# A change to a kernel

A Trainium2 kernel in raw Bass. Each change is traced through the code before it is run; then its result is given, and at the end why.

## The inputs

From the reference program:

~~~python
D_MODEL = 1024
BATCH = 1
SEQ = 256
DEPTH = 1
N_BRANCH = 4
BRANCH_WIDTH = 512
EPS = 1e-6
Q_BLOCK = 128
GM_GROUPS = 4
GM_CHUNK = 128
GM_GROUP_DIM = BRANCH_WIDTH // GM_GROUPS
DSA_HEADS = 4
DSA_HEAD_DIM = BRANCH_WIDTH // DSA_HEADS
DSA_LATENT = 128
IDX_HEADS = 4
IDX_DIM = 64
TOPK_MAX = 256
CONV_WIDTH = 3
FOX_HEADS = 4
FOX_HEAD_DIM = BRANCH_WIDTH // FOX_HEADS
W = BRANCH_WIDTH
IN_SPLITS = (
    W, W, W,
    W, DSA_LATENT, IDX_HEADS * IDX_DIM, IDX_DIM, IDX_HEADS, W,
    W, W, W, W,
    W, W, W, FOX_HEADS, W,
    N_BRANCH * D_MODEL,
)
IN_WIDTH = sum(IN_SPLITS)
N_META = 16
CHUNK = 64
META_PAD = (-N_META) % CHUNK
N_FGROUPS = 4
FGROUP_DIM = 128
F_WIDTH = N_FGROUPS * FGROUP_DIM
N_HEADS = 8
HEAD_DK = 128
HEAD_DV = 128
QK_WIDTH = N_HEADS * HEAD_DK
V_WIDTH = N_HEADS * HEAD_DV
QKV_WIDTH = 2 * QK_WIDTH + V_WIDTH
CONV_K = 5
SPLIT_SIZES = (F_WIDTH, QKV_WIDTH, V_WIDTH, 4 * N_HEADS, D_MODEL, D_MODEL)
IN_WIDTH_2 = sum(SPLIT_SIZES)
N_GROUPS = 8
def setup_inputs(seed=0):
    out = dict(first_inputs(seed))
    for name, value in second_inputs(seed + 1).items():
        if name != "x":
            out[name + "_2"] = value
    return out
def setup_inputs(seed=0):
    import zlib
    import numpy as np
    out = dict(_drawn_inputs(seed))
    spreads = {}
    factors = {'gm_ln_g': 3.941,
     'gm_ln_b': 8.0,
     'dsa_kv_g': 5.136,
     'fox_b_f': 2.703,
     'out_norm_g_2': 3.178,
     'b_router_group_2': 7.25,
     'b_router_expert_2': 7.294}
    for name, (base, spread) in spreads.items():
        noise = np.random.default_rng([zlib.crc32(name.encode()), seed]).standard_normal(out[name].shape)
        drawn = base * np.exp(spread * noise) if base else spread * noise
        out[name] = jnp.asarray(drawn.astype(out[name].dtype))
    for name, factor in factors.items():
        out[name] = (out[name] * factor).astype(out[name].dtype)
    return out
~~~

## The kernel

This version passes the check below. Parts that the changes do not touch are left out, as marked.

~~~python
from contextlib import ExitStack
import numpy as np
import concourse.bass as bass
from concourse import mybir
D = 1024
SEQ = 256
P = 128
KD = D // P
TT = SEQ // P
META = 16
LEN = SEQ + META
W1 = 512
# ... lines 13 to 16 left out
EPS = 1e-6
# ... lines 18 to 20 left out
SLOTS = 4
BLOCK = 4096
# ... lines 23 to 27 left out
COLS, _at = {}, 0
for _n, _w in (("norm_g", KD), ("final_g", KD), ("conv_w", 3 * CW), ("kv_g", 1), ("b_f", 1), ("norm1_g", KD),
               ("norm2_g", KD), ("last_g", KD), ("conv5", 5 * 24), ("out_g", 1)):
    COLS[_n] = (_at, _at + _w)
    _at += _w
N_COLS = _at
# ... lines 34 to 40 left out
        self.b, self.n, self.bank, self.order = b, n, bank, order
# ... lines 42 to 51 left out
def build(nc, A):
# ... lines 53 to 55 left out
    with ctx:
        sems = {}
        def sem(name):
            if name not in sems:
                sems[name] = ctx.enter_context(nc.semaphore(name))
            return sems[name]
        RING, ARENA = SLOTS * BLOCK, 36824
        with nc.sbuf_tensor("weights", [P, RING], f32) as weights, nc.sbuf_tensor("arena", [P, ARENA], f32) as arena:
# ... lines 64 to 70 left out
        def rounded(at, cols):
            assert at % 8 == 0
            name = f"{at}_{cols}"
            with nc.sbuf_tensor(f"below_{name}", [P, at], f32), nc.sbuf_tensor(f"rounded_{name}", [P, cols], f32r) as x:
                pass
            return x[:, :]
# ... lines 77 to 83 left out
        res = place(KD * LEN).rearrange("p (k t) -> p k t", k=KD)
        cols = place(N_COLS)
        consts_at = top[0]
        ident = place(P)
        ones = place(P)
# ... lines 89 to 91 left out
        tri = place(4 * P)
        top[0] = layer_base = -(-top[0] // 8) * 8
        def col(name, j=0):
            a = COLS[name][0]
            return cols[:, a + j:a + j + 1]
        stat_at = [0]
        def stat(n):
            a = stat_at[0]
            stat_at[0] += n
            assert stat_at[0] <= 256
            return stats[:, a:a + n]
        banks = [ctx.enter_context(nc.psum_tensor(f"bank{b}", [P, 512], f32)) for b in range(8)]
        full = [sem(f"bank{b}_full") for b in range(8)]
        free = [sem(f"bank{b}_free") for b in range(8)]
        fills, uses, turn, readers = {}, [0] * 8, {}, {}
        def fill(name, pool, block=None):
# ... lines 108 to 111 left out
            if block is not None:
                readers[block] = fills[name]
        def quarter(q):
            return slice(q % 2 * QUARTER, (q % 2 + 1) * QUARTER)
        WHOLE_SLOT = (0, 1, 0, 1, 0, 1, 0, 1, 2, 3, 0, 1)
        def whole_in(i):
# ... lines 118 to 123 stand in the diff
        GATE = {n: 14 + 3 * i for i, n in enumerate(ORDER)}
        WB = {n: 16 + 3 * i for i, n in enumerate(ORDER)}
        WO = 26
        FIN, K0, K1, V0, V1, GF, WF, Q0, Q1, ZB, GD, WD, WO2 = 28, 29, 30, 31, 32, 33, 35, 36, 37, 38, 40, 42, 44
# ... lines 128 to 132 left out
        h1_hi, h1_hi_r = chunked(both(KD * SEQ), KD)
# ... lines 134 to 154 left out
        gates_at = top[0]
# ... lines 156 to 170 left out
        rms = g_(SEQ)
        rstd1, warm = stat(TT), olat.rearrange("p h t -> p (h t)")[:, 0:512]
# ... lines 173 to 175 left out
        merged, merged_lo_r = chunked(both(KD * SEQ), KD)
        top[0] = layer_base
        hn, hn_hi_r = chunked(both(KD * LEN), KD)
# ... lines 179 to 186 left out
        hn_lo, hn_lo_r = chunked(both(KD * LEN), KD)
# ... lines 188 to 204 left out
        w_ab, w_ab_lo_r = chunked(both(KD * 32), KD)
        w_ab_hi, w_ab_hi_r = chunked(both(KD * 32), KD)
        rms2 = place(LEN)
# ... lines 208 to 215 left out
        f_T = f_T_f.rearrange("p (g t) -> p g t", g=4)
# ... lines 217 to 239 left out
        o_rn = [arena[:, zone + i * SEQ:zone + (i + 1) * SEQ] for i in range(2)]
        row_of = stat(7)
# ... lines 242 to 248 stand in the diff
        KEYS_AT = {key: i + 1 for i, key in enumerate("f00 f01 b10 b11 f10 f11".split())}
        VALUES_AT = {key: i + 1 for i, key in enumerate("b00 b01 f00 f01 b10 b11 f10 f11".split())}
        LE, GE = 0, 1
        amask = lambda m: tri[:, m * P:(m + 1) * P]
# ... lines 253 to 258 left out
        def four_of(bank, n=P, rows=P, heads=4):
# ... lines 260 to 299 left out
        r_rms, r_exp2, spare = stat(TT), stat(TT), stat(2)
# ... lines 301 to 317 left out
        def two(bank):
            return bank[:, :].rearrange("p (j t) -> p j t", j=2)
        @block.tensor
        def _(pe):
            def begin(name, pool=WK, block=None):
                fill(name, pool, block)
                f = fills[name]
                if f.n > 0:
                    pe.wait_ge(free[f.b], f.n)
                return f
            def end(f, last):
                last.then_inc(full[f.b], 1)
# ... lines 330 to 337 left out
            def project_T(names, b, x, n, stride=W1, kk=KD, per=2, pool=PJ, ready=None, column=0):
                cols, had = stride // 2, None
                for i, name in enumerate(names):
                    half, at = divmod(column + i * per * P, cols)
                    if half != had:
                        w, had = halved(b, half), half
                    f = begin(name, pool, 2 * b + half)
                    for j in range(per):
                        for k in range(kk):
                            if ready and i == j == 0:
                                signal, value = ready(k)
                                pe.wait_ge(sem(signal), value)
                            c = k * cols + at + j * P
                            last = matmul3(f.bank[:, j * n:(j + 1) * n], [m[:, c:c + P] for m in w],
                                           [m[:, k, :] for m in x], k == 0, k == kk - 1)
                    end(f, last)
# ... lines 354 to 364 left out
            def column_sums(name, src, n, done=0):
                f = begin(name)
                for k in range(KD):
                    pe.wait_ge(sem("squares"), done + k // 2 + 1)
                    last = nc.tensor.matmul(f.bank[:, 0:n], ones, src[:, k, :], start=k == 0, stop=k == KD - 1)
                end(f, last)
            def warm_up(bank, n):
                for _ in range(n):
                    nc.tensor.matmul(bank[:, :], warm[:, 0:P], warm, start=True, stop=True)
            def token_sums(name, src):
                f = begin(name)
                for t in range(TT):
                    for j in range(KD // 2):
                        if t == 0:
                            pe.wait_ge(sem("sq_pairs"), j + 2)
# ... lines 380 to 387 stand in the diff
                end(f, last)
            sq = h1_lo
            pe.wait_ge(sem("sq_pairs"), 1)
# ... lines 391 to 399 stand in the diff
            rows_of = lambda k, t=0, n=SEQ: [m[:, k, t * P:t * P + n] for m in h1]
            ff_, fk, fc = begin("f", WK, 0), begin("ki", PJ, 0), begin("c", WK, 0)
            last = {}
            for k in range(KD):
                pe.wait_ge(sem("normed"), k + 1)
# ... lines 405 to 519 left out
            for n in ORDER:
                for half in range(2):
                    project_T([f"g{n}{2 * half + j}" for j in range(2)], GATE[n] + half, h1, SEQ)
                pe.wait_ge(sem(f"y{n}"), 2)
# ... lines 524 to 537 stand in the diff
                    last = matmul3(f.bank[0:n, t * 32:(t + 1) * 32], [m[:, k, a:a + n] for m in hn_all],
                                   (w_ab_hi_r[:, k, :], w_ab_lo_r[:, k, :]), k == 0, k == KD - 1)
            end(f, last)
            project_T([f"k{h}" for h in range(4)], K0, hn_all, LEN, per=1)
            for g in range(4):
                pe.wait_ge(sem("f_T"), g + 1)
# ... lines 544 to 595 left out
            def to_tokens(kind, half, src, ready):
                pe.wait_ge(sem(f"{kind}_done"), ready)
# ... lines 598 to 911 left out
            def router_part(j):
                pe.wait_ge(sem("h2"), 2 * j + 2)
                for t, f in enumerate(logits_of):
                    for k in (2 * j, 2 * j + 1):
                        last = nc.tensor.matmul(f.bank[:, 0:72], m_T[:, k, t * P:(t + 1) * P], w_router[:, k, :],
                                                start=k == 0, stop=k == KD - 1)
# ... lines 918 to 924 stand in the diff
                                                start=k == 0, stop=k == KD - 1)
# ... lines 926 to 956 left out
            with pe.Fori(0, count) as p:
                with pe.Fori(0, N_GROUPS // 2) as pair:
                  for u in range(2):
# ... lines 960 to 976 left out
                    if u == 1:
                        pe.wait_ge(sem("odd_in"), 64 * (p * (N_GROUPS // 2) + pair) + 64)
# ... lines 979 to 998 left out
                    for i, b in enumerate((0, 1, 2, 7)):
                        for j in range(2):
                            c = (2 * i + j) * P
                            last = nc.tensor.matmul(banks[b][:, j * SEQ:(j + 1) * SEQ], yb[:, c:c + P], pick_T, start=True, stop=True)
                        last.then_inc(sem("scattered"), 1)
                read_count(pe, count)
# ... lines 1005 to 1015 stand in the diff
            last.then_inc(sem("ssq5"), 1)
        @block.scalar
        def _(act):
            halves = [0]
            def lead(n):
                for _ in range(n):
# ... lines 1022 to 1026 left out
                    for q in (2 * h, 2 * h + 1):
                        act.wait_ge(sem(f"slot{q % RAW}_in"), 16 * (q // RAW + 1))
                        nc.scalar.activation(w_hi[h % SPLIT][:, quarter(q)], raw[q % RAW], ACT.Copy).then_inc(sem("w_hi"), 1)
            def lead_for(name):
                while halves[0] < N_HALVES and readers[halves[0] - SPLIT].order < fills[name].order:
                    lead(1)
            def got(name):
                f = fills[name]
                lead_for(name)
                act.wait_ge(full[f.b], f.n + 1)
                return f
            chain = [0]
            def link(ins):
                chain[0] += 1
                ins.then_inc(sem("act_chain"), 1)
                act.wait_ge(sem("act_chain"), chain[0])
# ... lines 1043 to 1047 left out
            def quarter_hi(q):
                act.wait_ge(sem(f"slot{q % RAW}_in"), 16 * (q // RAW + 1))
                nc.scalar.activation(w_hi[q // 2][:, quarter(q)], raw[q % RAW], ACT.Copy).then_inc(sem("w_hi"), 1)
            def norm_hi(j):
                act.wait_ge(sem("h_rows"), j + 1)
                nc.scalar.activation(h1_hi_r[:, 2 * j:2 * j + 2, :], two(banks[H_BANKS[j]]), ACT.Copy).then_inc(sem("h_hi"), 1)
            sq = h1_lo
            act.wait_ge(sem("sq_pairs"), 1)
            nc.scalar.activation(nmax["f"][:, 0:1], warm[:, 0:1], ACT.Sqrt)
# ... lines 1057 to 1062 stand in the diff
            norm_hi(0)
            quarter_hi(2)
            norm_hi(1)
# ... lines 1066 to 1072 stand in the diff
                last = nc.scalar.activation(gates[:, t, 0:P], f.bank[:, t * SEQ:t * SEQ + P], ACT.Square,
                                            accum_out=css[:, t:t + 1])
            last.then_inc(sem("css"), 1)
            f = got("f")
# ... lines 1077 to 1083 stand in the diff
            link(nc.scalar.activation(ff[0:NH, 1, :], ff[0:NH, 1, :], ACT.Exp, scale=-1.0))
            nc.scalar.activation(ff[0:NH, 1, :], ff[0:NH, 1, :], ACT.Ln, bias=1.0).then_inc(sem("ln_f"), 1)
            evacuate("dq0", dq[:, 0:2, :], "dq", scale=P ** -0.5)
            evacuate("dq1", dq[:, 2:4, :], "dq", scale=P ** -0.5)
            for n, (t, odd) in enumerate(((0, 0), (0, 1), (1, 0), (1, 1))):
                f = got(f"dots{n}")
                dst = (relu0, relu1)[t][:, odd::2, :]
# ... lines 1091 to 1103 left out
            def exps(a, ts=range(TT)):
                for t in ts:
# ... lines 1106 to 1108 left out
                                                    bias=nmax[a][:, t * NH + h:t * NH + h + 1],
                                                    accum_out=psum[a][:, t * NH + h:t * NH + h + 1])
# ... lines 1111 to 1117 stand in the diff
            evacuate("dz0", y[3][:, 0:2, :], "dz", func=ACT.Silu)
# ... lines 1119 to 1128 left out
            for i, n in enumerate(ORDER):
                for j in range(4):
                    if i > 0:
                        lead_for(f"br{ORDER[i - 1]}{j}")
# ... lines 1133 to 1155 stand in the diff
            for p, t in regions:
                link(nc.scalar.activation(gx[p, t], gl[p, t], ACT.Abs))
                link(nc.scalar.activation(gx[p, t], gx[p, t], ACT.Exp, scale=-1.0))
# ... lines 1159 to 1188 left out
            def tokens(kind, half):
                dst, small = (k_tok, k_meta) if kind == "k" else (v_tok, v_meta)
# ... lines 1191 to 1247 left out
            def late_values(l):
                act.wait_ge(sem("new_v"), VALUES_AT[l.key])
                for i, h in enumerate(l.hs):
                    last = nc.scalar.activation(late_v[l.n][:, i, :], new_v[l.n][:, i, :], ACT.Copy,
                                                scale=krem[:, l.tile, l.j + h:l.j + h + 1])
# ... lines 1253 to 1346 left out
            for j in range(4):
                act.wait_ge(sem("h2"), 2 * j + 1)
                nc.scalar.activation(o_sq[:, 2 * j:2 * j + 2, :], res[:, 2 * j:2 * j + 2, META:], ACT.Square).then_inc(sem("squares"), 1)
            nc.scalar.activation(spare[:, 0:1], ones[:, 0:1], ACT.Sqrt)
            act.wait_ge(sem("variance"), 6)
            nc.scalar.activation(r_rms, r_rms, ACT.Sqrt).then_inc(sem("deviation"), 1)
# ... lines 1353 to 1369 left out
            with act.Fori(0, count) as p:
                with act.Fori(0, N_GROUPS // 2) as pair:
                  for u in range(2):
# ... lines 1373 to 1375 left out
                    nc.scalar.activation(xg[:, 0:4, :].rearrange("p k s -> p (k s)"), banks[0][:, :], ACT.Copy).then_inc(sem("xg"), 1)
                    act.wait_ge(sem("gate_up"), it + 1)
                    act.wait_ge(sem("hid"), it + 1)
                    nc.scalar.activation(act_g, banks[3][:, 0:FE], ACT.Silu).then_inc(sem("silu"), 1)
                    act.wait_ge(sem("hid_turned"), it + 1)
                    nc.scalar.activation(hid_T.rearrange("p f s -> p (f s)"), banks[4][:, 0:2 * P], ACT.Copy).then_inc(sem("hid_T"), 1)
                    act.wait_ge(sem("down"), 2 * it + 3)
                    nc.scalar.activation(yb[:, 0:512], banks[5][:, :], ACT.Copy).then_inc(sem("yb"), 1)
                read_count(act, count)
            for j in range(4):
                act.wait_ge(sem("moe_done"), 1)
                nc.scalar.activation(o_sq5[:, 2 * j:2 * j + 2, :], res[:, 2 * j:2 * j + 2, META:], ACT.Square).then_inc(sem("squares"), 1)
# ... lines 1388 to 1394 stand in the diff
            def got(name):
                f = fills[name]
                dve.wait_ge(full[f.b], f.n + 1)
                return f
            chain = [0]
            def link(ins):
                chain[0] += 1
                ins.then_inc(sem("dve_chain"), 1)
                dve.wait_ge(sem("dve_chain"), chain[0])
# ... lines 1404 to 1409 left out
            sq = h1_lo
            def rms_rows(name, i, n):
                f = got(name)
                nc.vector.tensor_scalar(rms[:, 0:n], f.bank[:, 0:n], 1.0 / D, EPS, ALU.mult, ALU.add).then_inc(sem("variance"), 1)
                dve.wait_ge(sem("deviation"), i)
                link(nc.vector.reciprocal(rms[:, 0:n], rms[:, 0:n]))
                dve.sem_inc(free[f.b], 1)
            def split(x, hi, lo):
                link(nc.vector.tensor_copy(hi, x))
                link(nc.vector.tensor_tensor(lo, x, hi.bitcast(f32), ALU.subtract))
            def split_y(n, i):
                js = slice(2 * i, 2 * i + 2)
                split(y[n][:, js], y_hi[n][:, js], y_lo[n][:, js])
            nc.vector.memset(warm, 0.0).then_inc(sem("sq_pairs"), 1)
            for j in range(KD // 2):
                dve.wait_ge(sem("squares"), j + 1)
                nc.vector.tensor_tensor(sq[:, 2 * j, :], sq[:, 2 * j, :], sq[:, 2 * j + 1, :], ALU.add).then_inc(sem("sq_pairs"), 1)
            sums = got("ssq1")
            nc.vector.tensor_scalar(rstd1, sums.bank[:, 0:TT], 1.0 / D, EPS, ALU.mult, ALU.add).then_inc(sem("variance"), 1)
            dve.wait_ge(sem("deviation"), 1)
            nc.vector.reciprocal(rstd1, rstd1).then_inc(sem("rstd"), 1)
            dve.wait_ge(sem("cols_in"), 16)
            dve.wait_ge(sem("res_in"), 16)
            row_bank = got("rms_rows")
            def norm_rows(j):
# ... lines 1435 to 1437 left out
                last.then_inc(sem("h_rows"), 1)
            def norm_lo(j):
                dve.wait_ge(sem("h_hi"), j + 1)
                pair = slice(2 * j, 2 * j + 2)
                nc.vector.tensor_tensor(h1_lo_r[:, pair, :], two(banks[H_BANKS[j]]), h1_hi_r[:, pair, :].bitcast(f32),
                                        ALU.subtract).then_inc(sem("normed"), 2)
            norm_rows(0)
            norm_rows(1)
            for j in range(KD // 2):
                norm_lo(j)
# ... lines 1448 to 1455 stand in the diff
            dve.sem_inc(sem("variance"), 1)
# ... lines 1457 to 1463 stand in the diff
                dve.sem_inc(sem("cn"), 1)
# ... lines 1465 to 1527 left out
            for t in range(TT):
# ... lines 1529 to 1531 left out
                link(nc.vector.tensor_scalar(av[:, t, :], f.bank[:, :], mv[:, 2 * t:2 * t + 1], None, ALU.subtract))
                dve.sem_inc(free[f.b], 1)
# ... lines 1534 to 1540 stand in the diff
                nc.vector.tensor_tensor(av[:, t, :], av[:, t, :], ln_rows[:, W1:], ALU.add).then_inc(sem("av"), 1)
            evacuate("au0", cpad[:, 0:2, 0:SEQ])
# ... lines 1543 to 1592 left out
            for i, n in enumerate(ORDER):
                for j in range(4):
                    f = got(f"br{n}{j}")
                    dve.wait_ge(sem("gate"), 4 * i + j + 1)
                    m = merged[:, 2 * j:2 * j + 2, :]
# ... lines 1598 to 1632 stand in the diff
            ab = f.bank[:, 0:96].rearrange("p (t j) -> p t j", t=3)
# ... lines 1634 to 1964 left out
            sums = [got(f"ssq4{t}") for t in range(TT)]
            for t in range(TT):
                last = nc.vector.tensor_scalar(r_rms[:, t:t + 1], sums[t].bank[:, 0:1], 1.0 / D, EPS, ALU.mult, ALU.add)
            last.then_inc(sem("variance"), 1)
            dve.wait_ge(sem("deviation"), 6)
# ... lines 1970 to 2035 left out
            with dve.Fori(0, count) as p:
                with dve.Fori(0, N_GROUPS // 2) as pair:
                  for u in range(2):
# ... lines 2039 to 2052 left out
                    nc.vector.tensor_copy(xg[:, 4:8, :].rearrange("p k s -> p (k s)"), banks[1][:, :]).then_inc(sem("xg"), 1)
                    dve.wait_ge(sem("gathered"), 3 * it + 3)
                    nc.vector.tensor_copy(pick_T, banks[2][:, 0:SEQ]).then_inc(sem("pick_T"), 1)
                    dve.wait_ge(sem("silu"), it + 1)
                    nc.vector.tensor_tensor(hid, act_g, banks[3][:, FE:2 * FE], ALU.mult).then_inc(sem("hid"), 1)
                    dve.wait_ge(sem("down"), 2 * it + 4)
                    nc.vector.tensor_copy(yb[:, 512:D], banks[6][:, :]).then_inc(sem("yb"), 1)
                    for i, b in enumerate((0, 1, 2, 7)):
                        dve.wait_ge(sem("scattered"), 4 * it + i + 1)
                        x = res[:, 2 * i:2 * i + 2, META:]
                        nc.vector.tensor_tensor(x, x, two(banks[b]), ALU.add).then_inc(sem("added"), 1)
                read_count(dve, count)
                nc.vector.tensor_scalar(code, code, -float(CAP), None, ALU.add).then_inc(sem("code"), 1)
# ... lines 2066 to 2072 stand in the diff
            nc.vector.tensor_scalar(rstd5, banks[3][:, 0:TT], 1.0 / D, EPS, ALU.mult, ALU.add).then_inc(sem("variance"), 1)
            dve.wait_ge(sem("deviation"), 7)
            nc.vector.reciprocal(rstd5, rstd5).then_inc(sem("rstd"), 1)
            dve.wait_ge(sem("ssq5"), 2)
            for k in range(KD):
                nc.vector.scalar_tensor_tensor(out_T[:, k, :], res[:, k, META:], col("last_g", k), banks[4][:, 0:SEQ], ALU.mult,
                                               ALU.mult).then_inc(sem("final"), 1)
        @block.gpsimd
        def _(pool):
            def trail(hs):
                for q in range(2 * hs.start, 2 * hs.stop):
                    pool.wait_ge(sem("w_hi"), q + 1)
                    hi, lo = w_hi[q // 2 % SPLIT][:, quarter(q)], w_lo[q // 2 % SPLIT][:, quarter(q)]
                    nc.gpsimd.tensor_tensor(lo, raw[q % RAW], hi.bitcast(f32), ALU.subtract).then_inc(sem("w_lo"), 1)
# ... lines 2087 to 2103 left out
            for i, lanes, src in ((2, slice(0, 16), y1), (3, slice(0, 16), y1), (0, slice(16, 32), y2), (1, slice(16, 32), y2),
                                (3, slice(16, 32), y2)):
                nc.gpsimd.tensor_copy(system[q[i], lanes, q[i]], src[q[i], lanes, :]).then_inc(sem("blocks_p"), 1)
# ... lines 2107 to 2124 left out
        def _(sp):
            sp.dma_start(res, A["hcatT"]).then_inc(sem("res_in"), 16)
            sp.dma_start(arena[:, consts_at:consts_at + 4 * P], A["consts"]).then_inc(sem("consts_in"), 16)
            sp.dma_start(cols, A["cols"]).then_inc(sem("cols_in"), 16)
            for h in range(N_HALVES):
# ... lines 2130 to 2133 left out
                if h == 4:
# ... lines 2135 to 2137 left out
                    sp.dma_start(wuk, A["wuk"]).then_inc(sem("small_in"), 16)
                    sp.dma_start(wuv, A["wuv"]).then_inc(sem("small_in"), 16)
# ... lines 2140 to 2146 stand in the diff
                    sp.dma_start(tri[:, 0:4 * P], A["tri"]).then_inc(sem("second_in"), 16)
                    sp.dma_start(level_mask, A["level"]).then_inc(sem("second_in"), 16)
# ... lines 2149 to 2158 left out
            def load_gate_up(q, u, js=range(PER)):
                for j in js:
                    name = "odd_in" if u else f"slot{WHOLE_SLOT[N_BLOCKS - ZB + j]}_in"
                    src = A["gate_up"][q, j] if isinstance(q, int) else A["gate_up"][bass.ds(q, 1), j].rearrange("o p c -> (o p) c")
                    sp.dma_start(gate_up[u][j], src).then_inc(sem(name), 16)
            def load_down(q):
                for j in range(2):
                    src = A["down"][q, j] if isinstance(q, int) else A["down"][bass.ds(q, 1), j].rearrange("o p c -> (o p) c")
                    sp.dma_start(down[j], src).then_inc(sem("down_in"), 16)
# ... lines 2168 to 2197 left out
            with sp.Fori(1, n_passes * (N_GROUPS // 2) - 1) as pair:
                refill(pair)
# ... lines 2200 to 2206 stand in the diff
    f32 = np.float32
# ... lines 2208 to 2231 left out
def lay_out(I):
# ... lines 2233 to 2249 left out
    cols = [chunks(a) for a in (I["norm_g"], I["final_g"], I["conv_w"], I["dsa_kv_g"])] + [b_f]
# ... lines 2251 to 2281 left out
    got = result.results[0]["o"]
    return np.ascontiguousarray(got.transpose(2, 1, 0).reshape(1, SEQ, D))
~~~

## The check

Each version is built for the chip and then run in the instruction-level simulator with its race detector on. The run must end, and the outputs must be finite and agree with the reference within bounds. A version can fail by a data race, a semaphore race, a deadlock, NaN or inf, wrong values, a read of memory that it has not written, or a refusal by the build. The simulator fills memory that was never written with NaN and refuses most reads of bytes that still belong to an earlier tile. The race detector takes semaphore waits and drains, with what follows from them, as order. Queue order serves between TensorE's matmuls and transposes, except in the row-tile case below; on another engine it does not order a compute instruction's write after an earlier compute instruction's read, whatever the distance. It also counts as data races, when nothing orders them, two engines on one PSUM bank and 32-partition quadrant, reads included; two matmuls from different row tiles of one tiling mode into one bank and quadrant; and two Pool instructions in which different Q7 cores both read or both write the same 16 partitions, the cores being counted from each operand's start partition. A wait on an engine's compute instruction covers its earlier compute instructions. Most reads of SBUF or PSUM bytes last written under another tensor's name are refused, padding included.

## Change 1, to the kernel above

~~~diff
--- before.py
+++ after.py
@@ -118,6 +118,7 @@
             return 16 * (2 * N_HALVES // RAW + WHOLE_SLOT[:i + 1].count(WHOLE_SLOT[i]))
         PJ, WK = (0, 1, 2), (3, 4, 5, 6, 7)
         H_BANKS = (7, 1, 6, 3)
+        SQ_BANKS, HN_BANKS = (5, 6), (5, 6)
         ROWS_IN, KEYS_IN = (3, 4), (5, 6)
         INDEX, BQ, DQ, DK, DV, AV, AU, AZ, DZ, BZ, CB, CC, CX, CZ = range(14)
         ORDER = (0, 3, 2, 1)
@@ -242,7 +243,13 @@
         z_g, g_g = (ring[3][:, i * 2048:(i + 1) * 2048].rearrange("p (j k t) -> p j k t", j=4, k=2) for i in range(2))
         Z_AT = 1
         QUERIES_AT = 0
-        sq_all = arena[:, layer_base + 3 * KD * LEN:layer_base + 4 * KD * LEN].rearrange("p (k t) -> p k t", k=KD)
+        RAW_AT = layer_base + 2 * KD * LEN
+        raw_hi_r, raw_lo_r = (rounded(RING + RAW_AT + i * KD * LEN, KD * LEN).rearrange("p (k t) -> p k t", k=KD) for i in range(2))
+        sum_x, sum_g = (arena[:, RAW_AT + 2 * KD * LEN + i * 512:RAW_AT + 2 * KD * LEN + (i + 1) * 512] for i in range(2))
+        both_g, factors2 = stat(KD), stat(2 * TT)
+        meta_n = tri[:, 0:KD * META].rearrange("p (k t) -> p k t", k=KD)
+        meta_sq = arena[:, gates_at + 1024:gates_at + 1024 + KD * META].rearrange("p (k t) -> p k t", k=KD)
+        meta_var = stat(META)
         UNITS = [(1, 0), (2, 0), (1, 1), (2, 1)]
         STEPS = [[Lane(d, step, half) for half in range(2) for d in "fb"] for step in range(2)]
         META_LEVELS = 4
@@ -380,8 +387,7 @@
                         last = nc.tensor.matmul(f.bank[:, t:t + 1], src[:, 2 * j, t * P:(t + 1) * P], ones[:, 0:1],
                                                 start=j == 0, stop=j == KD // 2 - 1)
                 end(f, last)
-            def token_rows(name, column, pool=WK):
-                f = begin(name, pool)
+            def token_rows(f, column):
                 for t in range(TT):
                     last = nc.tensor.matmul(f.bank[:, t * P:(t + 1) * P], column[:, t:t + 1].to_broadcast([P, P]), ident,
                                             start=True, stop=True)
@@ -391,9 +397,11 @@
             warm_up(banks[5], 4)
             pe.wait_ge(sem("consts_in"), 16)
             token_sums("ssq1", sq)
-            warm_up(banks[5], 1)
+            f = begin("rms_rows", (2,))
+            for k in range(KD):
+                nc.tensor.matmul(f.bank[:, SEQ:SEQ + META], ones, meta_sq[:, k, :], start=k == 0, stop=k == KD - 1)
             pe.wait_ge(sem("rstd"), 1)
-            token_rows("rms_rows", rstd1, (2,))
+            token_rows(f, rstd1)
             warm_up(banks[5], 2)
             w = w_hi[0], w_lo[0]
             part = lambda x, c, n: [m[:, c:c + n] for m in x]
@@ -524,14 +532,29 @@
                 project_T([f"br{n}{j}" for j in range(4)], WB[n], (y_hi[n], y_lo[n]), SEQ, stride=D, kk=CW)
             for half in range(2):
                 project_T([f"wo{2 * half + j}" for j in range(2)], WO + half, (h1_hi_r, merged_lo_r), SEQ,
-                          ready=lambda k: ("merged", 4 * 3 + k // 2 + 1))
-            column_sums("ssq2", sq, SEQ, 4)
-            column_sums("ssq3", sq_all, LEN, 8)
+                          ready=lambda k: ("merged", 4 * 3 + 2 * (k // 2) + 2))
             hn_all = hn_hi_r, hn_lo_r
             hn_x = [m[:, :, META:] for m in hn_all]
-            project_T([f"fin{g}" for g in range(4)], FIN, hn_all, LEN, per=1, ready=lambda k: ("normed", KD + k + 1))
+            def fourier_in(g):
+                project_T([f"fin{g}"], FIN, (raw_hi_r, raw_lo_r), LEN, per=1, column=g * P,
+                          ready=(lambda k: ("normed", KD + k + 1)) if g == 0 else None)
+            fourier_in(0)
+            f = begin("sums")
+            for s, src in enumerate((sum_g, sum_x)):
+                pe.wait_ge(sem("sq_pairs"), 12 + s)
+                for t in range(TT):
+                    for i in range(2):
+                        last = nc.tensor.matmul(f.bank[:, 2 * s + t:2 * s + t + 1], src[:, i * SEQ + t * P:i * SEQ + (t + 1) * P],
+                                                ones[:, 0:1], start=i == 0, stop=i == 1)
+            end(f, last)
+            fourier_in(1)
+            pe.wait_ge(sem("rstd"), 2)
+            token_rows(begin("rows12"), factors2[:, 0:TT])
+            token_rows(begin("rows1", (7,)), factors2[:, TT:])
+            fourier_in(2)
+            fourier_in(3)
             pe.wait_ge(sem("second_in"), 16 * 5)
-            pe.wait_ge(sem("normed"), 2 * KD + 1)
+            pe.wait_ge(sem("normed"), 3 * KD + 1)
             f = begin("ab")
             for t, (a, n) in enumerate(((0, META), (META, P), (META + P, P))):
                 for k in range(KD):
@@ -918,7 +941,7 @@
                     if j == 3:
                         end(f, last)
             def sums_part(j):
-                pe.wait_ge(sem("squares"), 12 + j + 1)
+                pe.wait_ge(sem("squares"), 13 + j + 1)
                 for t, f in enumerate(sums_of):
                     for k in (2 * j, 2 * j + 1):
                         last = nc.tensor.matmul(f.bank[:, 0:1], o_sq[:, k, t * P:(t + 1) * P], ones[:, 0:1],
@@ -1005,11 +1028,11 @@
             for t in range(TT):
                 for j in range(KD // 2):
                     if t == 0:
-                        pe.wait_ge(sem("sq_pairs"), 5 + j + 1)
+                        pe.wait_ge(sem("sq_pairs"), 13 + j + 1)
                     last = nc.tensor.matmul(banks[3][:, t:t + 1], o_sq5[:, 2 * j, t * P:(t + 1) * P], ones[:, 0:1],
                                             start=j == 0, stop=j == KD // 2 - 1)
             last.then_inc(sem("ssq5"), 1)
-            pe.wait_ge(sem("rstd"), 2)
+            pe.wait_ge(sem("rstd"), 3)
             for t in range(TT):
                 last = nc.tensor.matmul(banks[4][:, t * P:(t + 1) * P], rstd5[:, t:t + 1].to_broadcast([P, P]), ident,
                                         start=True, stop=True)
@@ -1057,6 +1080,7 @@
             act.wait_ge(sem("res_in"), 16)
             for j in range(4):
                 nc.scalar.activation(sq[:, 2 * j:2 * j + 2, :], res[:, 2 * j:2 * j + 2, META:], ACT.Square).then_inc(sem("squares"), 1)
+            nc.scalar.activation(meta_sq, res[:, :, 0:META], ACT.Square).then_inc(sem("squares"), 1)
             for q in (0, 1): quarter_hi(q)
             act.wait_ge(sem("variance"), 1)
             nc.scalar.activation(rstd1, rstd1, ACT.Sqrt).then_inc(sem("deviation"), 1)
@@ -1066,7 +1090,10 @@
             norm_hi(2)
             quarter_hi(3)
             norm_hi(3)
-            for q in (4, 5): quarter_hi(q)
+            quarter_hi(4)
+            act.wait_ge(sem("variance"), 2)
+            nc.scalar.activation(meta_var, meta_var, ACT.Sqrt).then_inc(sem("deviation"), 1)
+            quarter_hi(5)
             halves[0] = SPLIT
             f = got("c")
             for t in range(TT):
@@ -1077,7 +1104,7 @@
             act.wait_ge(sem("cols_in"), 16)
             link(nc.scalar.activation(ff[0:NH, 0, :], f.bank[0:NH, 0:SEQ], ACT.Identity, bias=col("b_f")[0:NH]))
             act.sem_inc(free[f.b], 1)
-            act.wait_ge(sem("variance"), 2)
+            act.wait_ge(sem("variance"), 3)
             nc.scalar.activation(css, css, ACT.Sqrt).then_inc(sem("deviation"), 1)
             evacuate("qi", qi, "qiki")
             link(nc.scalar.activation(ff[0:NH, 1, :], ff[0:NH, 0, :], ACT.Abs))
@@ -1111,7 +1138,7 @@
                     last.then_inc(sem("soft_exp"), 1)
             exps("f")
             lead_for("av1")
-            act.wait_ge(sem("variance"), 3)
+            act.wait_ge(sem("variance"), 4)
             nc.scalar.activation(lnsd, lnsd, ACT.Sqrt).then_inc(sem("deviation"), 1)
             evacuate("az0", y[0][:, 0:2, :], "az", func=ACT.Silu)
             evacuate("az1", y[0][:, 2:4, :], "az", func=ACT.Silu)
@@ -1133,23 +1160,43 @@
                         act.wait_ge(sem("merged"), 4 * (i - 1) + j + 1)
                     evacuate(f"g{n}{j}", gates[:, 2 * j:2 * j + 2, :], "gate", func=ACT.Sigmoid)
             for j in range(4):
+                lead_for(f"br{ORDER[3]}{j}")
+                act.wait_ge(sem("merged"), 4 * 3 + 2 * j + 1)
+                nc.scalar.activation(h1_hi_r[:, 2 * j:2 * j + 2, :], two(fills[f"br{ORDER[3]}{j}"].bank),
+                                     ACT.Copy).then_inc(sem("h_hi"), 1)
+            for j in range(4):
                 lead_for(f"wo{j}")
                 act.wait_ge(sem("x1"), j + 1)
-                nc.scalar.activation(sq[:, 2 * j:2 * j + 2, :], res[:, 2 * j:2 * j + 2, META:], ACT.Square).then_inc(sem("squares"), 1)
-            lead_for("ssq2")
-            act.wait_ge(sem("variance"), 4)
-            nc.scalar.activation(rms, rms, ACT.Sqrt).then_inc(sem("deviation"), 1)
+                x1 = two(fills[f"wo{j}"].bank)
+                if j == 0:
+                    link(nc.scalar.activation(raw_hi_r[:, :, 0:META], meta_n, ACT.Copy))
+                pair = res[:, 2 * j:2 * j + 2, META:]
+                link(nc.scalar.activation(pair, x1, ACT.Copy))
+                for i, k in enumerate((2 * j, 2 * j + 1)):
+                    last = nc.scalar.activation(raw_hi_r[:, k, META:], x1[:, i, :], ACT.Copy, scale=both_g[:, k:k + 1])
+                last.then_inc(sem("h_hi"), 1)
+                if j > 0:
+                    act.wait_ge(sem("sq_pairs"), 5 + 2 * j)
+                of_g, of_x = (two(banks[b]) for b in SQ_BANKS)
+                for i, k in enumerate((2 * j, 2 * j + 1)):
+                    last = nc.scalar.activation(of_g[:, i, :], pair[:, i, :], ACT.Square, scale=col("final_g", k))
+                last.then_inc(sem("squares"), 1)
+                nc.scalar.activation(of_x, pair, ACT.Square).then_inc(sem("squares"), 1)
+            lead_for("fin0")
+            nc.scalar.activation(spare[:, 0:1], ones[:, 0:1], ACT.Sqrt)
+            lead_for("sums")
+            f = fills["sums"]
+            act.wait_ge(sem("variance"), 5)
+            nc.scalar.activation(f.bank[:, 8:8 + 2 * TT], factors2, ACT.Sqrt).then_inc(sem("deviation"), 1)
+            for part_hi, part_raw in ((hn_hi_r, raw_hi_r), (hn_lo_r, raw_lo_r)):
+                nc.scalar.activation(part_hi[:, :, 0:META], part_raw[:, :, 0:META].bitcast(f32), ACT.Copy)
+            lead_for("fin2")
             for j in range(4):
-                act.wait_ge(sem("final"), 2 * j + 2)
-                nc.scalar.activation(sq_all[:, 2 * j:2 * j + 2, :], res[:, 2 * j:2 * j + 2, :], ACT.Square).then_inc(sem("squares"), 1)
-            lead_for("ssq3")
-            act.wait_ge(sem("variance"), 5)
-            nc.scalar.activation(rms2, rms2, ACT.Sqrt).then_inc(sem("deviation"), 1)
-            for g in range(4):
-                f = got(f"fin{g}")
-                link(nc.scalar.activation(f_T[:, g, :], f.bank[:, 0:LEN], ACT.Copy))
-                act.sem_inc(free[f.b], 1)
-                act.sem_inc(sem("f_T"), 1)
+                act.wait_ge(sem("h_rows"), 4 + j + 1)
+                nc.scalar.activation(hn_hi_r[:, 2 * j:2 * j + 2, META:], two(banks[HN_BANKS[j % 2]]), ACT.Copy).then_inc(sem("h_hi"), 1)
+            lead_for("fin3")
+            act.wait_ge(sem("second_in"), 16 * 5)
+            nc.scalar.activation(w_ab_hi_r, w_ab, ACT.Copy).then_inc(sem("h_hi"), 1)
             regions = ((slice(0, META), slice(0, 1)), (slice(0, P), slice(1, 3)))
             lead_for("ab")
             act.wait_ge(sem("ab"), 1)
@@ -1388,7 +1435,7 @@
             act.wait_ge(sem("variance"), 7)
             nc.scalar.activation(rstd5, rstd5, ACT.Sqrt).then_inc(sem("deviation"), 1)
             for i in (1, 3):
-                act.wait_ge(sem("final"), KD + 2 * i + 2)
+                act.wait_ge(sem("final"), 2 * i + 2)
                 act.dma_start(A["o"][:, 2 * i:2 * i + 2, :], out_T[:, 2 * i:2 * i + 2, :]).then_inc(sem("out"), 16)
         @block.vector
         def _(dve):
@@ -1448,8 +1495,19 @@
                 if j + 2 < KD // 2:
                     norm_rows(j + 2)
             dve.wait_ge(sem("normed"), KD)
+            dve.sem_inc(free[sums.b], 1)
+            nc.vector.tensor_scalar(meta_var, row_bank.bank[:, SEQ:SEQ + META], 1.0 / D, EPS, ALU.mult,
+                                    ALU.add).then_inc(sem("variance"), 1)
+            link(nc.vector.tensor_tensor(both_g, cols[:, COLS["final_g"][0]:COLS["final_g"][1]],
+                                         cols[:, COLS["norm1_g"][0]:COLS["norm1_g"][1]], ALU.mult))
+            dve.wait_ge(sem("deviation"), 2)
+            meta_row = row_bank.bank[:, SEQ + META:SEQ + 2 * META]
+            link(nc.vector.reciprocal(meta_row, meta_var))
+            for k in range(KD):
+                last = nc.vector.scalar_tensor_tensor(meta_n[:, k, :], res[:, k, 0:META], col("norm1_g", k), meta_row,
+                                                      ALU.mult, ALU.mult)
+            link(last)
             dve.sem_inc(free[row_bank.b], 1)
-            dve.sem_inc(free[sums.b], 1)
             f = got("c")
             dve.wait_ge(sem("css"), 1)
             link(nc.vector.tensor_scalar(css, css, 1.0 / P, EPS, ALU.mult, ALU.add))
@@ -1457,7 +1515,7 @@
             for t in range(TT):
                 nc.vector.tensor_scalar(wi[:, t * NH:(t + 1) * NH], f.bank[:, t * SEQ + P:t * SEQ + P + NH],
                                         NH ** -0.5 * IDX ** -0.5, None, ALU.mult)
-            dve.wait_ge(sem("deviation"), 2)
+            dve.wait_ge(sem("deviation"), 3)
             link(nc.vector.reciprocal(css, css))
             for t in range(TT):
                 link(nc.vector.tensor_scalar(cn[:, t, :], f.bank[:, t * SEQ:t * SEQ + P], css[:, t:t + 1], None, ALU.mult))
@@ -1534,7 +1592,7 @@
                 link(nc.vector.tensor_scalar(lnsd[:, t:t + 1], mv[:, 2 * t + 1:2 * t + 2], EPS, None, ALU.add))
             softmax_out("f")
             dve.sem_inc(sem("variance"), 1)
-            dve.wait_ge(sem("deviation"), 3)
+            dve.wait_ge(sem("deviation"), 4)
             link(nc.vector.reciprocal(lnsd, lnsd))
             for t in range(TT):
                 link(nc.vector.scalar_tensor_tensor(av[:, t, :], av[:, t, :], lnsd[:, t:t + 1], ln_rows[:, 0:W1], ALU.mult, ALU.mult))
@@ -1598,35 +1656,94 @@
                     g = gates[:, 2 * j:2 * j + 2, :]
                     if i == 0:
                         link(nc.vector.tensor_tensor(m, two(f.bank), g, ALU.mult))
-                    else:
-                        link(nc.vector.tensor_tensor(g, two(f.bank), g, ALU.mult))
-                        link(nc.vector.tensor_tensor(m, m, g, ALU.add))
+                        dve.sem_inc(free[f.b], 1)
+                        dve.sem_inc(sem("merged"), 1)
+                        continue
+                    link(nc.vector.tensor_tensor(two(f.bank), two(f.bank), g, ALU.mult))
+                    if i < 3:
+                        link(nc.vector.tensor_tensor(m, two(f.bank), m, ALU.add))
+                        dve.sem_inc(free[f.b], 1)
+                        dve.sem_inc(sem("merged"), 1)
+                        continue
+                    link(nc.vector.tensor_tensor(two(f.bank), two(f.bank), m, ALU.add))
+                    dve.sem_inc(sem("merged"), 1)
+                    dve.wait_ge(sem("h_hi"), 4 + j + 1)
+                    js = slice(2 * j, 2 * j + 2)
+                    link(nc.vector.tensor_tensor(merged_lo_r[:, js], two(f.bank), h1_hi_r[:, js].bitcast(f32), ALU.subtract))
                     dve.sem_inc(free[f.b], 1)
-                    if i == 3:
-                        js = slice(2 * j, 2 * j + 2)
-                        split(merged[:, js], h1_hi_r[:, js], merged_lo_r[:, js])
                     dve.sem_inc(sem("merged"), 1)
             for j in range(4):
                 f = got(f"wo{j}")
-                r = res[:, 2 * j:2 * j + 2, META:]
-                link(nc.vector.tensor_tensor(r, r, two(f.bank), ALU.add))
-                dve.sem_inc(free[f.b], 1)
+                x1 = two(f.bank)
+                link(nc.vector.tensor_tensor(x1, x1, res[:, 2 * j:2 * j + 2, META:], ALU.add))
                 dve.sem_inc(sem("x1"), 1)
-            rms_rows("ssq2", 4, SEQ)
+                dve.wait_ge(sem("h_hi"), 8 + j + 1)
+                if j == 0:
+                    link(nc.vector.tensor_tensor(raw_lo_r[:, :, 0:META], meta_n, raw_hi_r[:, :, 0:META].bitcast(f32), ALU.subtract))
+                for i, k in enumerate((2 * j, 2 * j + 1)):
+                    last = nc.vector.scalar_tensor_tensor(raw_lo_r[:, k, META:], x1[:, i, :], both_g[:, k:k + 1],
+                                                          raw_hi_r[:, k, META:].bitcast(f32), ALU.mult, ALU.subtract)
+                link(last)
+                dve.sem_inc(sem("normed"), 2)
+                dve.sem_inc(free[f.b], 1)
+                for s, dst in enumerate((sum_g, sum_x)):
+                    dve.wait_ge(sem("squares"), 5 + 2 * j + s + 1)
+                    b = banks[SQ_BANKS[s]]
+                    if j == 0:
+                        link(nc.vector.tensor_copy(dst, b[:, :]))
+                    else:
+                        link(nc.vector.tensor_tensor(dst, b[:, :], dst, ALU.add))
+                    dve.sem_inc(sem("sq_pairs"), 1)
+            sums = got("sums")
+            of_g, of_x = sums.bank[:, 0:TT], sums.bank[:, TT:2 * TT]
+            nc.vector.tensor_scalar(factors2[:, TT:], of_x, 1.0 / D, EPS, ALU.mult, ALU.add)
+            link(nc.vector.tensor_scalar(factors2[:, 0:TT], of_x, EPS / D, EPS * EPS, ALU.mult, ALU.add))
+            nc.vector.scalar_tensor_tensor(factors2[:, 0:TT], of_g, 1.0 / D, factors2[:, 0:TT], ALU.mult,
+                                           ALU.add).then_inc(sem("variance"), 1)
+            dve.wait_ge(sem("deviation"), 5)
+            link(nc.vector.reciprocal(factors2, sums.bank[:, 8:8 + 2 * TT]))
+            dve.sem_inc(sem("rstd"), 1)
+            dve.sem_inc(free[sums.b], 1)
+            rows12 = got("rows12")
+            def hn_rows(j):
+                for i, k in enumerate((2 * j, 2 * j + 1)):
+                    last = nc.vector.scalar_tensor_tensor(banks[HN_BANKS[j % 2]][:, i * SEQ:(i + 1) * SEQ], res[:, k, META:],
+                                                          both_g[:, k:k + 1], rows12.bank[:, 0:SEQ], ALU.mult, ALU.mult)
+                last.then_inc(sem("h_rows"), 1)
+            def hn_low(j):
+                dve.wait_ge(sem("h_hi"), 12 + j + 1)
+                pair = slice(2 * j, 2 * j + 2)
+                link(nc.vector.tensor_tensor(hn_lo_r[:, pair, META:], two(banks[HN_BANKS[j % 2]]),
+                                             hn_hi_r[:, pair, META:].bitcast(f32), ALU.subtract))
+                dve.sem_inc(sem("normed"), 2)
+            def take_fourier(g):
+                f = got(f"fin{g}")
+                nc.vector.tensor_tensor(f_T[:, g, META:], f.bank[:, META:LEN], rms2[:, 0:SEQ], ALU.mult)
+                link(nc.vector.tensor_copy(f_T[:, g, 0:META], f.bank[:, 0:META]))
+                dve.sem_inc(free[f.b], 1)
+                dve.sem_inc(sem("f_T"), 1)
+            hn_rows(0)
+            hn_rows(1)
+            link(nc.vector.tensor_copy(rms2[:, 0:SEQ], rows12.bank[:, 0:SEQ]))
+            take_fourier(0)
+            hn_low(0)
+            hn_rows(2)
+            take_fourier(1)
+            hn_low(1)
+            hn_rows(3)
+            hn_low(2)
+            hn_low(3)
+            take_fourier(2)
+            take_fourier(3)
+            dve.sem_inc(free[rows12.b], 1)
+            f = got("rows1")
             for k in range(KD):
-                nc.vector.scalar_tensor_tensor(res[:, k, META:], res[:, k, META:], col("final_g", k), rms, ALU.mult,
-                                               ALU.mult).then_inc(sem("final"), 1)
-            f = got("ssq3")
-            nc.vector.tensor_scalar(rms2, f.bank[:, 0:LEN], 1.0 / D, EPS, ALU.mult, ALU.add).then_inc(sem("variance"), 1)
-            dve.wait_ge(sem("deviation"), 5)
-            link(nc.vector.reciprocal(rms2, rms2))
+                last = nc.vector.scalar_tensor_tensor(res[:, k, META:], res[:, k, META:], col("final_g", k), f.bank[:, 0:SEQ],
+                                                      ALU.mult, ALU.mult)
+            link(last)
             dve.sem_inc(free[f.b], 1)
-            for k in range(KD):
-                nc.vector.scalar_tensor_tensor(hn_hi_r[:, k, :], res[:, k, :], col("norm1_g", k), rms2, ALU.mult, ALU.mult)
-                link(nc.vector.scalar_tensor_tensor(hn_lo[:, k, :], res[:, k, :], col("norm1_g", k), rms2, ALU.mult, ALU.mult))
-                nc.vector.tensor_tensor(hn_lo_r[:, k, :], hn_lo[:, k, :], hn_hi_r[:, k, :].bitcast(f32), ALU.subtract).then_inc(sem("normed"), 1)
-            dve.wait_ge(sem("second_in"), 16 * 5)
-            split(w_ab, w_ab_hi_r, w_ab_lo_r)
+            dve.wait_ge(sem("h_hi"), 17)
+            link(nc.vector.tensor_tensor(w_ab_lo_r, w_ab, w_ab_hi_r.bitcast(f32), ALU.subtract))
             dve.sem_inc(sem("normed"), 1)
             regions = ((slice(0, META), slice(0, 1)), (slice(0, P), slice(1, 3)))
             f = got("ab")
@@ -2066,7 +2183,7 @@
                 dve.wait_ge(sem("code"), p + 1)
             dve.sem_inc(sem("moe_done"), 1)
             for j in range(KD // 2):
-                dve.wait_ge(sem("squares"), 16 + j + 1)
+                dve.wait_ge(sem("squares"), 17 + j + 1)
                 nc.vector.tensor_tensor(o_sq5[:, 2 * j, :], o_sq5[:, 2 * j, :], o_sq5[:, 2 * j + 1, :],
                                         ALU.add).then_inc(sem("sq_pairs"), 1)
             dve.wait_ge(sem("ssq5"), 1)
@@ -2140,7 +2257,7 @@
                     sp.dma_start(wsT, A["wsT"]).then_inc(sem("ws_in"), 16)
                     sp.dma_start(bs[0:1, :], A["bs"]).then_inc(sem("small_in"), 16)
                 if h == 2 * FIN + 3:
-                    sp.wait_ge(sem("final"), KD)
+                    sp.wait_ge(sem("normed"), 2 * KD)
                     sp.dma_start(dft_d, A["dft_d"]).then_inc(sem("second_in"), 16)
                     sp.dma_start(dft_l, A["dft_l"]).then_inc(sem("second_in"), 16)
                     sp.dma_start(w_ab, A["w_ab"]).then_inc(sem("second_in"), 16)
@@ -2200,7 +2317,7 @@
             sp.wait_ge(sem("down"), n_passes * (2 * N_GROUPS))
             load_down(N_GROUPS - 1)
             for i in (0, 2):
-                sp.wait_ge(sem("final"), KD + 2 * i + 2)
+                sp.wait_ge(sem("final"), 2 * i + 2)
                 sp.dma_start(A["o"][:, 2 * i:2 * i + 2, :], out_T[:, 2 * i:2 * i + 2, :]).then_inc(sem("out"), 16)
             sp.wait_ge(sem("out"), 64)
 def constants():
~~~

### Trace

1. Hunks in the diff's order.
 - Setup: `SQ_BANKS` and `HN_BANKS` name banks 5 and 6. New names are `RAW_AT`, `raw_hi_r`, `raw_lo_r`, `sum_x`, `sum_g`, `both_g`, `factors2`, `meta_n` (over `tri`), `meta_sq` (arena at `gates_at + 1024`, 128 columns) and `meta_var`. `sq_all` goes.
 - PE start: `token_rows` takes a fill; eight matmuls read `meta_sq` into columns 256:272 of the `rms_rows` bank, which is bank 2 or another bank of pool `(2,)`, i.e. bank 2.
 - PE middle: `ssq2` and `ssq3` go; `fourier_in`, `sums`, `rows12` and `rows1` come; the `merged` and `normed` waits are renumbered.
 - PE late: `squares` 13+, `sq_pairs` 13+, `rstd` 3.
 - ACT: a `meta_sq` square with a `squares` increment, a `meta_var` root, copies for `merged`, x1 and raw, squares into banks 5/6, hn copies, a `w_ab` copy.
 - DVE: meta normalisation, reworked merge, x1, `sums`, hn rows and `f_T`; renumbered waits.
 - SP: `normed` 16 replaces `final` 8; output waits lose `KD`.

2. Renumbering of `squares`. ACT gives 4 in the first loop, the `meta_sq` square makes 5, the wo loop adds 2 per trip to 13, `o_sq` gives 17, then `o_sq5`. DVE waits `5 + 2 * j + s + 1`: j=0 gives 6 and 7, j=3 gives 12 and 13. PE waits 14 to 17 and DVE 18 to 21. All agree.

3. `sq_pairs`: memset 1, four adds make 5, the wo loop adds eight to reach 13. PE waits 12 for `sum_g` and 13 for `sum_x`; the last trip writes `sum_g` at 12 and `sum_x` at 13. ACT at j=1 waits 7, j=3 waits 11, which is both sums of the previous trip. The tail waits 14 to 17. These agree.

4. `variance` and `deviation`: rstd1 1, meta 2, css 3, lnsd 4, factors2 5, r_rms 6, rstd5 7 on both sides. `rstd`: 1, then 2 after `factors2`, then 3 for rstd5. These agree.

5. `h_hi`: 4 from `norm_hi`, 8 after the merged copies, 12 after raw, 16 after hn, 17 after `w_ab`. DVE waits 5..8, 9..12, 13..16 and 17. `normed`: 8, 16, 24, 25; PE waits `KD + k + 1` (k=0: 9, k=7: 16) and 25. `merged`: 12 plus two per j gives 20; PE waits `12 + 2 * (k // 2) + 2`, so 14 to 20, and ACT 13, 15, 17, 19. These agree. `final` drops to 8 in all, which the new output waits match; any wait in the omitted lines is not visible.

6. First write and first read of `meta_sq`. The writer is ACT: `nc.scalar.activation(meta_sq, res[:, :, 0:META], ACT.Square).then_inc(sem("squares"), 1)`, the fifth increment. The first reader is PE: `nc.tensor.matmul(f.bank[:, SEQ:SEQ + META], ones, meta_sq[:, k, :], ...)`. Which wait on PE covers increment 5?
 - PE has waited on `sq_pairs` 1 and `consts_in` 16.
 - `token_sums("ssq1", sq)` waits on `sq_pairs` `j + 2`, so 2, 3, 4 and 5.
 - DVE raises `sq_pairs` to 5 after `dve.wait_ge(sem("squares"), j + 1)` with j=3, so after `squares` 4.
 - `begin("rms_rows", (2,))` waits on `free` only if `f.n > 0`, and a free from an earlier fill, if any, does not speak of ACT's fifth square. Bank 2 is in pool PJ and nothing before it on PE uses that pool (`ssq1` takes WK by default).
 - `pe.wait_ge(sem("rstd"), 1)` stands after the eight matmuls. That one would have covered the square, since ACT's root follows it in program order, but it comes too late.

7. Could an indirect path order the pair? `squares` at 4 means ACT's fourth pair is done; a wait on a compute instruction covers earlier compute ones, and `meta_sq` is the one after. `cols_in`, `res_in` and `consts_in` come from DMAs and say nothing of ACT. Lines 390 to 399 are contiguous on PE across the hunk, so no omitted line lies between. The path closes nowhere: the read and the write are unordered.

8. What would the bytes hold? In time, ACT's 128-column square is likely finished before DVE's fourth add and PE's `ssq1` matmuls, so values may come out right; if late, `meta_sq` would be unwritten. Either way the race detector, which goes by waits, has no order for the pair on any schedule.

9. Is `meta_sq` disturbed later? ACT's css squares write `gates[:, t, 0:P]`, at the low end of gates. The reads end before `rms_rows` is full, which DVE takes with `got`, so later gate evacuations come after. This part closes.

10. `rms_rows` bank: the meta group and the two token groups use disjoint columns, and each group finishes before the next `start=True`. The Trainium skill's PSUM page says that the first matmul's flag clears bits, not data, so columns 256:272 survive. DVE puts the reciprocal in columns 272:288 with `link` before reading it. Closed.

11. `meta_n` lies on `tri`. SP loads `tri` after `normed` 16; both readers, ACT's raw_hi copy and DVE's raw_lo subtraction, run at j=0 before `normed` passes 10. Closed.

12. x1: DVE adds into the `wo` bank with `link`, then ACT copies to `res` after `x1`. DVE's next use of that bank waits `h_hi` 9+j, and ACT's later squares read `pair`, in `res`. Banks do not collide here. ACT writes banks 5 and 6 with no `free` wait; whether a fill stands in them depends on omitted lines 108 to 111, so that stays open.

13. `factors2`: the `link` on the second write covers the first write, the third write increments `variance`, and ACT writes columns 8:12 of the `sums` bank after it; DVE then waits `deviation` 5. Closed.

14. Ranking. The missing order between ACT's `meta_sq` square and PE's eight matmuls is certain on every schedule and sits near the start of the kernel. The open question on banks 5 and 6 is later and only possible. The semaphore counts are consistent, so no hang is foreseen. The forecast is a reported data race on `meta_sq`.

Verdict before the run: it fails with a data race (chance of passing: 4 in 100).

### Result

The version failed with a data race.

~~~text
RaceCondition: Single-core race (core 0)
READ(arena) without proper synchronization with prior op WRITE(arena) which is Activation instruction #6, but this READ is only synchronized with Activation instructions through #5.
Prior Instruction I-5787 : ACT Activation out=[dt.float32@arena_set+24600:[[36824, 128], [1, 128]]] in=[dt.float32@arena_set:[[36824, 128], [272, 8], [1, 16]], 0, 1, 0] func=ActivationFunctionType.Square  update:S[squares]++1
Current Instruction I-70 :  PE Matmult out=[dt.float32@bank2_set+256:[[512, 128], [1, 16]]] in=[dt.float32@arena_set+24600:[[36824, 128], [1, 16]], dt.float32@arena_set+2479:[[36824, 128], [1, 128]]] start_tensor_calc=True stop_tensor_calc=False tile_size=(128, 128) tile_position=(0, 0) 
~~~

## Trying a fix

Step 6 found this. Activation #6 is the `meta_sq` square at `arena` offset 24600; PE's synchronization reaches only #5, the fourth pair's square. Matmult I-70 is the k=0 read into `bank2`. PE needs `squares` at 5 before those matmuls; later waits come too late.

~~~diff
--- before.py
+++ after.py
@@ -399,4 +399,5 @@
             token_sums("ssq1", sq)
             f = begin("rms_rows", (2,))
+            pe.wait_ge(sem("squares"), 5)
             for k in range(KD):
                 nc.tensor.matmul(f.bank[:, SEQ:SEQ + META], ones, meta_sq[:, k, :], start=k == 0, stop=k == KD - 1)
~~~

`squares` reaches 5 only when ACT's `meta_sq` square completes, so all eight matmuls come after it. ACT needs only `res_in` and earlier work for that square, so the wait closes no cycle, and no count changes. The remaining risk is a fault the first one hid: banks 5 and 6 are written without a `free` wait, and the fills chosen by the left-out lines may meet them. The renumbered counts agree, so a pass is more likely than not. Chance of passing: 77 in 100.

The patched version passed the check.

The run confirms that the eight matmuls on `meta_sq` are now ordered and that the later bank uses draw no report in the check; the patched version was not run on a chip. The patch cures the fault and keeps the whole change. It gives up only PE's freedom to start those matmuls before the fifth square ends. Moving `pe.wait_ge(sem("rstd"), 1)` above them would also order them, but would hold them for `rstd1` too.

## Why change 1 failed

The deciding rule comes from the check: semaphore waits, with what follows from them, give order, and a wait on an engine's compute instruction covers its earlier compute instructions but no later one. Before the change only a warm-up stood in the place of these matmuls, and the `sq_pairs` waits covered all the squares that PE had read by then. The Trainium skill's architecture overview says that the engines run in parallel and that unsynchronised access to the same memory is a real hazard. A chip could therefore read stale bytes (not run).

The trace in hindsight. The forecast was right, and steps 6 and 7 decided it. The pass of the patched version settles, for the check only, the doubt of step 12 about ACT writing banks 5 and 6, which rested on left-out lines, and the doubt of step 5 about unseen waits on `final`. Step 8's remark that the values may come out right was not tested.

To carry over. When an added instruction reads a buffer that another engine writes, find an order before the read that covers that very write, such as a wait on its own increment or on a later compute instruction of the writing engine, directly or through a third engine. Here a wait chain that ended one increment earlier, and a covering wait placed after the reads, both left it open.
